# A change to a kernel

A Trainium2 kernel in raw Bass. Each change is traced through the code before it is run; then its result is given, and at the end why.

## The inputs

From the reference program:

~~~python
D_MODEL = 1024
BATCH = 1
SEQ = 512
DEPTH = 1
POOL_WINDOWS = (2, 4, 8, 16)
N_POOL_GROUPS = len(POOL_WINDOWS)
POOL_GROUP_DIM = D_MODEL // 8
POOL_WIDTH = N_POOL_GROUPS * POOL_GROUP_DIM
SSD_WIDTH = D_MODEL
SSD_HEAD_DIM = 64
SSD_HEADS = SSD_WIDTH // SSD_HEAD_DIM
SSD_GROUPS = 2
HEADS_PER_GROUP = SSD_HEADS // SSD_GROUPS
SSD_STATE = 128
SSD_CONV = 4
SSD_CHUNK = 128
CONV_DIM = SSD_WIDTH + 2 * SSD_GROUPS * SSD_STATE
MIX_WIDTH = POOL_WIDTH + SSD_WIDTH
IN_PROJ_DIM = POOL_WIDTH + SSD_WIDTH + CONV_DIM + SSD_HEADS
PEER_HEADS = 8
PEER_TOPK = 16
N_KEYS = 128
N_EXPERTS = N_KEYS * N_KEYS
D_KEY = 256
PEER_BLOCK = 128
N_MOD = 6
EPS = 1e-6
N_META = 16
CHUNK = 64
N_PAD = CHUNK - N_META
GLA_HEADS = 4
GLA_DK = 128
GLA_DV = 256
GLA_KEY = GLA_HEADS * GLA_DK
GLA_VAL = GLA_HEADS * GLA_DV
GATE_RANK = 16
GATE_TAU = 16.0
SSM_WIDTH = D_MODEL
SSM_GROUP = 16
SSM_GROUPS = SSM_WIDTH // SSM_GROUP
SSM_STATE = 64
D_FF = 4 * D_MODEL
Q_END = GLA_KEY
def setup_inputs(seed=0):
    out = dict(first_inputs(seed))
    for name, value in second_inputs(seed + 1).items():
        if name != "x":
            out[name + "_2"] = value
    return out
def setup_inputs(seed=0):
    import zlib
    import numpy as np
    out = dict(_drawn_inputs(seed))
    spreads = {}
    factors = {'norm_mix': 4.142,
     'norm_ffn': 4.466,
     'pool_b': 7.705,
     'conv_b': 4.951,
     'ssd_norm': 5.695,
     'a_re_2': 8.0,
     'b_re_2': 3.555,
     'b_im_2': 3.54,
     'c_re_2': 3.595,
     'c_im_2': 3.537,
     'b_glu_2': 4.681}
    for name, (base, spread) in spreads.items():
        noise = np.random.default_rng([zlib.crc32(name.encode()), seed]).standard_normal(out[name].shape)
        drawn = base * np.exp(spread * noise) if base else spread * noise
        out[name] = __import__('jax').numpy.asarray(drawn.astype(out[name].dtype))
    for name, factor in factors.items():
        out[name] = (out[name] * factor).astype(out[name].dtype)
    return out
~~~

## The kernel

This version passes the check below. Parts that the changes do not touch are left out, as marked.

~~~python
import numpy as np
from contextlib import ExitStack, contextmanager
import concourse.bass as bass
from concourse import mybir
F32 = mybir.dt.float32
F32R = mybir.dt.float32r
BF16 = mybir.dt.bfloat16
U32 = mybir.dt.uint32
ALU = mybir.AluOpType
ACT = mybir.ActivationFunctionType
AX = mybir.AxisListType
P = 128
D, T = 1024, 512
# ... lines 14 to 28 left out
NB = T2 // SB
NBM = META // SB
NBT = NB - NBM
GP = P // S5H
# ... lines 33 to 39 stand in the diff
GCHUNK = 32
NGC = TD // GCHUNK
NGATH = 5
SPB = 8
# ... lines 44 to 52 left out
PAR = {}
# ... lines 54 to 60 left out
TWO_PI = 2.0 * np.pi
MAGIC = 12582912.0
C1 = 6.28125
C2 = float(np.float32(TWO_PI - 6.28125))
PI_IN = 3.1415925
STAGES = {
    "in": (24, 8, 1, T), "out": (8, 12, 1, T), "query": (16, 8, 1, T),
# ... lines 68 to 72 left out
NSLOT, SLOT = 4, 2048
SHARED = {
    "act_events": [("cact", 1), ("sq1", 8), ("rt1", 1), ("h_ready", 8), ("dt_e", 1), ("eacs", 1), ("cdec", 1),
                   ("dte", 1), ("conv_out", 12), ("btok", 2), ("dec_e", 16), ("sq2", 8), ("rt2", 1), ("sq3", 8), ("rt3", 1),
                   ("h2_ready", 8),
                   ("rt5", 1), ("rt4", 1), ("alow", 2), ("ln_e", 1), ("ge1", 1),
                   ("ge2", 1), ("ge3", 1), ("ge4", 1), ("sq6", 4), ("rt6", 4), ("gs", 8),
                   ("rt7", 1), ("e2_set", 1), ("rt9", 1)],
    "act_1": [("sc_set", 16)],
    "act_2": [("gate_e", 1)],
    "act_3": [("slots_T", 3)],
    "act_4": [("vtok", 9), ("s5_S", 8)],
    "act_5": [("o_set", 8), ("s5_y", 8)],
    "pe_events": [("ss1", 1), ("dt_mm", 1), ("btok_mm", 2), ("cb_mm", 2), ("xs_mm", 8), ("st_mm", 6),
                  ("pool_mm", 4), ("ss2", 1), ("ss3", 1), ("ss5", 1), ("ss4", 1), ("alow_mm", 1), ("gate_mm", 4),
                  ("ss6", 4), ("ss7", 1), ("ss8", 1), ("ss9", 1)],
    "pe_1": [("row_mm", 16), ("sc_mm", 4), ("gla_tr", 9)],
    "pe_2": [("diag_mm", 16), ("slots_mm", 1), ("gla_sc", 8)],
    "pe_3": [("yoff_mm", 6), ("e_u", 128), ("gla_o", 8), ("s5_Smm", 8)],
    "pe_4": [("yt_mm", 8), ("e_y", 128), ("gla_st", 8), ("s5_Zmm", 16)],
    "pe_5": [("acol_mm", 1), ("s5_ymm", 8)],
    "dma_1": [("g_stored0", 96), ("T_in", 1024)],
    "dve_events": [("pads", 1), ("xr", 8), ("dt_x", 1), ("a_col", 1), ("conv_acc", 12), ("xdt", 8), ("cbm", 2), ("hst", 6),
                   ("ymix", 8), ("xr2", 8), ("hsplit", 1), ("xf_ready", 8), ("gate_lin", 4), ("gd", 1),
# ... lines 97 to 99 left out
    "dve_1": [("dte_x", 1), ("sc_free", 4), ("ktok", 9)],
    "dve_2": [("xdte", 3), ("mdec", 16), ("gate_x", 1), ("sm", 8)],
    "dve_3": [("yoff", 6), ("sel", 1), ("st", 32)],
    "dve_4": [("ytok", 8), ("b_hot", 96), ("s5_w", 8)],
# ... lines 104 to 120 left out
    def base(self, name):
        return PLACE.get(name, (name, 0))[1]
FREE = "free"
class Turn:
    def __init__(self, eng, sems, own):
        self.eng, self.sems, self.own = eng, sems, own
        self.base, self.k, self.per, self.i = {}, {}, {}, None
# ... lines 128 to 143 left out
    def wait(self, sem, value):
        self.eng.wait_ge(self.sems[sem], self.sems.base(sem) + value)
    @contextmanager
    def loop(self, n, **per):
        with self.eng.Fori(0, n) as i:
# ... lines 149 to 154 left out
def build(nc, io):
    ctx = ExitStack()
    with ctx:
        def sb(name, shape, dt=F32):
            return ctx.enter_context(nc.sbuf_tensor(name, shape, dt))
        S = Sems(nc, ctx)
# ... lines 161 to 173 left out
        RING = 0
        X = NSLOT * SLOT
        XW = KT * T2
        H = X + XW
        R0 = H + XW
        def reg(off, n, parts=P):
            return A[0:parts, off:off + n]
# ... lines 181 to 194 left out
        def bank(b, w=512, parts=P):
            return PS[0:parts, b * 512:b * 512 + w]
# ... lines 197 to 225 left out
        HST = X
        BTOK = X + 3072
        ADA = POOLU
        CACT = YMIX
        HHI, HLO = R0, R0 + KT * TD
        DHI, UHI = HLO + KT * TD, HLO + KT * TD + 2048
        ACTB = UHI + 2048
# ... lines 233 to 238 stand in the diff
        assert OH + 2048 <= ARENA
        IDXD, IDXU, GSP, DOT, WSP = (X + 128 * n for n in range(5))
        I1T, I2T, GT = (X + 640 + TD * n for n in range(3))
        WB = X + 640
        HS = WB + 4 * TD
        PV = HS + 1024
        PUI = PV + 256
        PIF = PUI + 256
# ... lines 247 to 250 left out
        STG = CAND, PV + 1152
        assert STG[1] + 4096 <= R0 and SELX + 4 * 384 <= R0
        GB = 2
        OA, OB = UHI, UHI + GB * 512
        GATH = PV
# ... lines 256 to 258 left out
        YTOKS, XRES = DHI, ACTB
        oh16, tf16, ix16, io16 = (nc.alloc_sbuf_tensor_at(f"look_{n}", [P, w_], BF16, offset=at + 4 * (OH + o_))
                                  for n, w_, o_ in (("oh", 2048, 0), ("tf", 256, 1024), ("ix", 256, 1152), ("io", 128, 1280)))
        draw = lambda r: RING + r * SLOT + 1024
        uraw = lambda r: RING + r * SLOT
        wa = lambda b: WB + 2 * TD * b
        wh = lambda b: WB + 2 * TD * b + TD
        for o_, n_, size_ in ((HHI, 2 * KT * TD, TD), (DHI, 4096, 1024), (WB, 4 * TD, TD)):
# ... lines 267 to 285 left out
        WW, CS, SSB, S2, MSK = (X + n for n in (0, 1024, 2080, 3136, 3664))
        assert MSK + 528 <= X + XW
# ... lines 288 to 293 left out
        LR = S5A + 192 + 576
        LI, LMG = LR + 576, LR + 1152
        T5 = LR + 1728
        ANG = T5 + 1056
        BBP = ANG + 1056
        VT = BBP + 256
        assert VT + 1152 <= UHI + 2048
        TAB = POOLU
        WT, V9A, V9B, WWD, KALL, CSD = (TAB + n for n in (0, 1152, 2304, 3456, 5504, 7552))
        assert CSD + 2 * 1056 <= ARENA
# ... lines 304 to 327 left out
        units, tiles, arr = {}, {}, {}
# ... lines 329 to 358 left out
        def split_products(pe, name, rhs):
            nt, kt, parts, w = STAGES[name]
            with pe.Fori(0, nt // 4) as i:
                for j in range(4):
                    for p in range(parts):
# ... lines 364 to 366 left out
                        if p == 0:
                            pe.wait_ge(S["bank_free"], S.base("bank_free") + i * 4 + (tiles[name] + j + 1))
# ... lines 369 to 385 left out
        def load_stage(sp, name):
# ... lines 387 to 390 left out
            if first:
                for k in range(KT):
                    sp.dma_start(reg(X + k * T, T), io["xT"][k * P:(k + 1) * P, :]).then_inc(S[f"x_in{k}"], 16)
# ... lines 394 to 419 left out
        def far_tile(pe, name, v, src, k0, k1, ready=None):
            nt, kt, parts, w = STAGES[name]
            s = v % NSLOT
            if k0 == 0:
                pe.wait_ge(S[f"w_in{s}"], S.base(f"w_in{s}") + 16 * (arr[name][s] + v // NSLOT + 1))
                pe.wait_ge(S["bank_free"], S.base("bank_free") + tiles[name] + v + 1)
# ... lines 426 to 432 left out
        def stage_products(pe, name, rhs):
            nt, kt, parts, w = STAGES[name]
            cols = [(0, w)] if w <= 512 else [(0, w // 2), (w // 2, w // 2)]
            with pe.Fori(0, nt // 4) as i:
                for j in range(4):
                    for p in range(parts):
# ... lines 439 to 441 left out
                        if p == 0:
                            pe.wait_ge(S["bank_free"], S.base("bank_free") + i * 4 + (tiles[name] + j + 1))
# ... lines 444 to 457 left out
        def ev(tn, name, first):
            tn.base["bank_free"] = 4 + tiles[name] + first
        TAB_W = {"out": {4: 0, 6: 1}, "query": {1: 2, 3: 3, 6: 4, 8: 5, 11: 6, 13: 7}}
        TAB_K = {"out": {5: 0, 7: 1}, "query": {2: 2, 4: 3, 7: 4, 9: 5, 12: 6, 14: 7}}
# ... lines 462 to 487 left out
        def _(sp):
            load_stage(sp, "in")
            load_stage(sp, "out")
            load_stage(sp, "query")
            def load_down(n):
                if n >= NSLOT:
                    sp.wait_ge(S["e_u"], S.base("e_u") + n - 3)
                sp.dma_start(reg(draw(n % NSLOT), 1024), io["down"][n]).then_inc(S[f"down_in{n % NSLOT}"], 16)
# ... lines 496 to 504 left out
            sp.wait_ge(S["unit_done"], S.base("unit_done") + units["query"])
            for n in range(NSLOT):
                load_down(n)
            sp.wait_ge(S["unit_done"], S.base("unit_done") + units["query"] + 16)
            for n in range(NSLOT):
                load_up(n)
            for n in range(NSLOT, EB + NSLOT):
                load_down(n)
# ... lines 513 to 525 stand in the diff
                load_up(NSLOT + q)
                if q % 4 == 3 and q // 4 + 2 < NKEY // 4:
                    load_gates(q // 4 + 2)
                if q == 110:
# ... lines 530 to 551 left out
            sp.wait_ge(S["bank_free"], S.base("bank_free") + 4 + tiles["in2"] + 20)
# ... lines 553 to 602 left out
            sp.dma_start(A[:, X:X + XW].rearrange("p (k t) -> p k t", k=KT)[:, :, META:T2],
                         io["spill"].rearrange("p (k t) -> p k t", k=KT)).then_inc(S["x_back"], 16)
            load_split(sp, ("glu", "out2", "ff1a", "ff2a", "ff1b", "ff2b"))
            for k in range(KT):
                sp.wait_ge(S["h_end"], S.base("h_end") + k + 1)
                sp.dma_start(io["out"][k * P:(k + 1) * P, :], tok1(X + k * T2)).then_inc(S["stored"], 16)
            sp.wait_ge(S["stored"], S.base("stored") + 16 * KT)
        @block.gpsimd
        def _(pool):
# ... lines 612 to 621 left out
            with pool.Fori(1, 6) as i:
# ... lines 623 to 629 left out
            def store_tables(u):
# ... lines 631 to 637 left out
                pool.wait_ge(S["s5_cs"], S.base("s5_cs") + 2 * u + 2)
                pool.dma_start(io["s5cs"][u], reg(CSD + b * 1056, 1056)).then_inc(S[st], 16)
# ... lines 640 to 642 left out
            pool.dma_start(reg(X, KT * T).rearrange("p (k t) -> p k t", k=KT), io["xT"].rearrange("(k p) t -> p k t", p=P))\
# ... lines 644 to 647 left out
            store_tables(0)
            store_tables(1)
            pool.wait_ge(S["h2_ready"], S.base("h2_ready") + 8)
            pool.dma_start(reg(KEYS, 2048), io["keys"]).then_inc(S["keys_in"], 16)
# ... lines 652 to 658 stand in the diff
                pool.wait_ge(S["d_hi"], S.base("d_hi") + n + 1)
                nc.gpsimd.tensor_tensor(rr(draw(n % NSLOT), 1024, "l"), reg(draw(n % NSLOT), 1024),
                                        rr(DHI + (n % 2) * 1024, 1024).bitcast(F32), ALU.subtract)\
                    .then_inc(S["d_loA"], 1)
# ... lines 663 to 676 left out
            pool.dma_start(A[:, X:X + XW].rearrange("p (k t) -> p k t", k=KT)[:, :, 0:META],
# ... lines 678 to 684 left out
            def lows(q, n):
                if n >= NSLOT:
                    with pool.Fori(0, n // NSLOT) as i:
# ... lines 688 to 694 left out
            pool.dma_start(io["spill"].rearrange("p (k t) -> p k t", k=KT),
                           A[:, X:X + XW].rearrange("p (k t) -> p k t", k=KT)[:, :, META:T2]).then_inc(S["x_spilled"], 16)
            lows(4, SPLITS - 4)
        @block.scalar
        def _(act):
# ... lines 700 to 702 left out
            def act_(out, in_, f, sem=None, **kw):
                do(sc.activation(out, in_, f, **kw), sem)
            def norm_root(out, src_bank, sem, scale=1.0 / D):
                act_(out, src_bank, ACT.Sqrt, sem, scale=scale, bias=EPS)
            wait("c_in", 16)
            act_(reg(CACT, D), reg(CACT, D), ACT.Silu, "cact")
            for k in range(KT):
                wait(f"x_in{k}", 16)
                act_(reg(H + k * T, T), reg(X + k * T, T), ACT.Square, "~sq1")
            act_(tick[:, 7:8], reg(CACT, 1), ACT.Sqrt, scale=0.0, bias=1.0)
# ... lines 713 to 716 left out
            def modulated(shift0, sem, done):
                for k in range(KT):
                    wait(sem, k + 1)
                    h = reg(H + k * T, T)
                    act_(h, h, ACT.Identity, "~" + done, scale=gsc[:, k:k + 1], bias=mod[:, shift0 + k:shift0 + k + 1])
            modulated(0, "xr", "h_ready")
            wait("pads", 1)
            def conv_in(m):
                wait("unit_done", m + 1)
                act_(reg(XRAW + m * XRW + 4, T), bank(in_bank(m)), ACT.Copy, "~bank_free")
                wait("bank_free", 4 + m + 1)
                act_(reg(CONV + m * T, T), reg(XRAW + m * XRW + 1, T), ACT.Copy, "~conv_0",
                     scale=par[:, PAR["conv_w"][0] + 4 * m:PAR["conv_w"][0] + 4 * m + 1])
# ... lines 730 to 741 left out
            def decay(h):
                wait("row_mm", h + 1)
# ... lines 744 to 746 left out
                for c in range(NCH):
                    act_(reg(m + c * P, P), bank(h % 2)[:, c * P:(c + 1) * P], ACT.Relu, FREE if c < 3 else None, scale=-1.0,
                         bias=acol[:, c * 16 + h:c * 16 + h + 1])
                act_(reg(m, T), reg(m, T), ACT.Exp, "~dec_e", scale=-1.0)
# ... lines 751 to 753 left out
            act_(dt_t, dtx, ACT.Abs)
            act_(dt_t, dt_t, ACT.Exp, scale=-1.0)
# ... lines 756 to 773 left out
            act_(reg(BTOK, 512), bank(4), ACT.Copy, "~btok")
            act_(reg(BTOK + 512, 512), bank(5), ACT.Copy, "~btok")
# ... lines 776 to 808 left out
            act_(mag8, reg(AR5, 64), ACT.Exp, "s5_e", scale=float(SB))
            act_(reg(SN1, 64), reg(SN1, 64), ACT.Sin, "s5_e")
            act_(reg(CS1, 64), reg(CS1, 64), ACT.Sin, "s5_e")
            wait("s5_x", 2)
            act_(reg(LMG, 576), reg(LMG, 576), ACT.Exp, "s5_e")
            act_(reg(LR, 576), reg(LR, 576), ACT.Sin, "s5_e")
            act_(reg(LI, 576), reg(LI, 576), ACT.Sin, "s5_e")
            def set_W(u):
                if u >= 2:
                    wait(f"s5_st{u % 2}", 64 * (u // 2))
                wait("s5_Wmm", u + 1)
                for h in range(2):
# ... lines 821 to 828 stand in the diff
                    act_(reg(KALL + u % 2 * 1024 + h * 512, 512, S5H), bank(1 + 2 * h, 512, S5H), ACT.Copy, "~s5_K")
            def x1_square(k):
                wait("bank_free", 4 + tiles["out"] + k + 1)
                act_(reg(H + k * T, T), reg(X + k * T, T), ACT.Square, "~sq3")
# ... lines 833 to 842 left out
            x1_square(6)
            x1_square(7)
            act_(tick[:, 7:8], tick[:, 7:8], ACT.Sqrt)
# ... lines 846 to 854 stand in the diff
                if v in TAB_K["query"]:
                    set_K(TAB_K["query"][v])
            for n in range(2):
                wait(f"s5_st{n}", 256)
            def hi_d(n):
                wait(f"down_in{n % NSLOT}", 16 * (n // NSLOT + 1))
                if n >= 2:
                    wait("e_u", n - 1)
                act_(rr(DHI + (n % 2) * 1024, 1024), reg(draw(n % NSLOT), 1024), ACT.Copy, "~d_hi")
            def hi_u(n):
                wait(f"up_in{n % NSLOT}", 16 * (n // NSLOT + 1))
                if n >= 2:
                    wait("e_y", n - 1)
                act_(rr(UHI + (n % 2) * 1024, 1024), reg(uraw(n % NSLOT), 1024), ACT.Copy, "~u_hi")
# ... lines 869 to 884 stand in the diff
                        wait("sc_free", tb + 1)
                gelu(n)
            for n in range(EB):
                if n:
                    hi_d(n + 1)
                gelu_early(n)
            hi_d(EB + 1)
# ... lines 892 to 895 left out
            for n, at_ in enumerate((I1T, I2T, GT)):
                act_(reg(at_, TD), bank(n, TD), ACT.Copy, "~slots_T")
            tn.base["g_evac"] = GB
            for c in range(NGC):
                if c >= 2:
                    wait(f"g_stored{c % 2}", 16 * (c // 2))
                stg = reg(STG[c % 2], GCHUNK * P).rearrange("p (j t) -> p t j", j=P)
                with tn.loop(8 // GB, g_evac=GB) as i:
                    for u_ in range(GB):
# ... lines 905 to 916 stand in the diff
                if EA + q + 1 < NKEY:
                    hi_d(EA + q + 1)
                if q + 1 < NKEY:
                    hi_u(q + 1)
                if EA + q < NKEY:
                    wait("e_w", q + 1)
                    gelu(EA + q)
# ... lines 924 to 928 left out
            for n in range(2 * DT):
                b = n % DT * 2 + n // DT
                act_(reg(YTOKS + (b // 2) * 1024 + (b % 2) * 512, 512), bank(b), ACT.Copy, "~y_set")
            act_(tick[:, 7:8], con("sgn"), ACT.Sqrt, bias=1.0)
            for k in range(KT):
                wait("xf_ready", k + 1)
                act_(reg(SQ5 + k * T, T), reg(YACC + k * T, T), ACT.Square, "~sq5", scale=g_sq[:, k:k + 1])
            wait("meta_in", 16)
            act_(reg(SQM, KT * META).rearrange("p (k t) -> p k t", k=KT),
                 reg(X, XW).rearrange("p (k t) -> p k t", k=KT)[:, :, 0:META], ACT.Square, "~sqm")
            weights_hi(tn, "in2q", None, 0)
            wait("ss5", 1)
            act_(RS[:, META:T2], bank(7), ACT.Sqrt, "~rt5", scale=1.0 / D, bias=EPS * EPS)
            wait("ssm", 1)
            act_(RS[:, 0:META], bank(5, META), ACT.Sqrt, "~rtm", scale=1.0 / D, bias=EPS)
            for k in range(KT):
                act_(reg(SQ4 + k * T, T), reg(YACC + k * T, T), ACT.Square, "~sq4")
            for k in range(KT):
                wait("xn_f", k + 1)
                act_(rr(XH1 + k * T2, T2, "p"), reg(XN + k * T2, T2), ACT.Copy, "~xn_hi")
            act_(rr(WAH, P, "w"), w16[:, P:2 * P], ACT.Copy, "wa_hi")
# ... lines 950 to 953 left out
            for v in range(4):
                wait("unit_done", units["in2q"] + v + 1)
                act_(tok1(PQ + v * T2), bank(2 * v), ACT.Copy, "~bank_free")
                weights_hi(tn, "in2q", None, v + 2)
                if v == 0:
                    wait("alow_mm", 1)
                    for h in range(2):
                        act_(A[0:16, EE + h * 264:EE + (h + 1) * 264], bank(1 + 2 * h, 264, 16), ACT.Copy, "~alow")
            E4, L4 = reg(EE, 4 * T2), reg(LA, 4 * T2)
            wait("gate_lin", 4)
            act_(E4, L4, ACT.Abs)
            act_(E4, E4, ACT.Exp, scale=-1.0)
            act_(E4, E4, ACT.Ln, "ln_e", bias=1.0)
            ev(tn, "in2", 0)
            evacuate(tn, "in2", 0, 4, lambda j, i: act_(
                halves(A[:, bass.ds(i * (4 * T2) + (PK + j * T2), T2)]), pair(j), ACT.Copy, "bank_free"), True)
            wait("gd", 1)
            act_(E4, L4, ACT.Exp, "ge1")
            for m in range(8):
                wait("unit_done", units["in2"] + 4 + m + 1)
                act_(halves(reg(PVV + m * T2, T2)), pair(m % 4), ACT.Copy, "bank_free")
                weights_hi(tn, "in2", None, m + 6)
                if m == 1:
                    wait("gq", 1)
                    act_(E4, L4, ACT.Exp, "ge2", scale=-1.0)
# ... lines 979 to 996 left out
            for s in range(32):
# ... lines 998 to 1005 left out
                if s in GLA_A:
                    c = GLA_A[s]
                    L = GCH[c][1]
                    wait("gla_tr", c + 1)
# ... lines 1010 to 1109 left out
        def _(pe):
            mm = nc.tensor.matmul
# ... lines 1112 to 1125 left out
            def drained(name):
                pe.wait_ge(S["bank_free"], S.base("bank_free") + 4 + tiles[name] + STAGES[name][0])
# ... lines 1128 to 1138 left out
            def ssd_row(h):
# ... lines 1140 to 1144 left out
                last.then_inc(S["row_mm"], 1)
# ... lines 1146 to 1164 left out
            def pool_mix(g):
                pe.wait_ge(S["pooled"], S.base("pooled") + g + 1)
                pe.wait_ge(S["pool_out"], S.base("pool_out") + g)
                mm(bank(7), reg(PWT + g * P, P), reg(YMIX + g * T, T), start=True, stop=True).then_inc(S["pool_mm"], 1)
# ... lines 1169 to 1183 left out
            for v in range(1, 12):
                in_part(pe, v, 0, KT)
                if v == 4:
                    pe.wait_ge(S["a_col"], S.base("a_col") + 1)
                    mm(bank(5)[:, 0:64], causal, a_col, start=True, stop=True)
                    mm(bank(5)[:, 64:128], ones, a_col, start=True, stop=True).then_inc(S["acol_mm"], 1)
# ... lines 1190 to 1290 left out
            def table_K(u):
# ... lines 1292 to 1294 left out
                for g in range(GP):
                    last = mm(bank(1 + g // 4 * 2, 512, 16)[:, (g % 4) * P:(g % 4 + 1) * P],
# ... lines 1297 to 1305 left out
            for v in range(4, 8):
                far_tile(pe, "out", v, YMIX, 0, 12)
                tables_after("out", v)
                if v == 6:
                    for k in range(4):
# ... lines 1311 to 1336 stand in the diff
                    a_, b_ = ((hi, HHI), (hi, HLO), (raw, HHI))[n]
                    w__ = rr(a_ + k * P, P, "l" if a_ == raw else "e")
                    last = mm(bank(b, TD), w__, rr(b_ + k * TD, TD), start=(j == 0), stop=(j == 23))
                if j1 == 24:
                    last.then_inc(S["e_u"], 1)
            def down_unit(raw, hi, b):
                down_part(raw, hi, b, 0, 24)
            def up_unit(b, hi, lo, first=False, final=False):
                for tt_ in range(DT):
                    for n, (w__, x__) in enumerate(((wh(b), hi), (wa(b), hi), (wh(b), lo))):
                        for hf in range(2):
                            last = mm(bank(2 * tt_ + hf), rr(w__ + tt_ * P, P), rr(x__ + hf * 512, 512),
                                      start=(first and n == 0), stop=(final and n == 2))
                last.then_inc(S["e_y"], 1)
            with pe.Fori(0, EB // NSLOT) as i:
                for r in range(NSLOT):
                    pe.wait_ge(S["d_loA"], S.base("d_loA") + i * NSLOT + (r + 1))
                    pe.wait_ge(S["e_g"], S.base("e_g") + i * NSLOT + (r + 1))
                    down_unit(draw(r), DHI + (r % 2) * 1024, 6 + r % 2)
            pe.wait_ge(S["sel"], S.base("sel") + 1)
            for n in range(3):
                for tt_ in range(DT):
# ... lines 1359 to 1377 stand in the diff
                pe.wait_ge(S["e_g"], S.base("e_g") + i * NSLOT + (EA + r + 1))
                down_unit(draw(r), DHI + (r % 2) * 1024, 6 + r % 2)
                pe.wait_ge(S["u_lo"], S.base("u_lo") + i * NSLOT + (r + 1))
# ... lines 1381 to 1384 left out
            with pe.Fori(1, ED // NSLOT) as i:
                for r in range(NSLOT):
                    both(i, r)
            with pe.Fori(0, EA // NSLOT - 1) as i:
# ... lines 1389 to 1405 left out
            for k in range(KT):
                pe.wait_ge(S["sq5"], S.base("sq5") + k + 1)
                last = mm(bank(7), ones, reg(SQ5 + k * T, T), start=(k == 0), stop=(k == 7))
# ... lines 1409 to 1411 left out
            for k in range(KT):
                last = mm(bank(5, META), ones, reg(SQM + k * META, META), start=(k == 0), stop=(k == 7))
            last.then_inc(S["ssm"], 1)
            for k in range(KT):
                pe.wait_ge(S["sq4"], S.base("sq4") + k + 1)
                last = mm(bank(3), ones, reg(SQ4 + k * T, T), start=(k == 0), stop=(k == 7))
# ... lines 1418 to 1420 left out
            def q_tile(v):
                hi, lo = hi_lo(v)
                pe.wait_ge(S["l_lo"], S.base("l_lo") + su["in2q"] + v + 1)
                pe.wait_ge(S["bank_free"], S.base("bank_free") + tiles["in2q"] + v + 1)
                for k in range(KT):
                    if v == 0:
                        pe.wait_ge(S["xn_split"], S.base("xn_split") + k + 1)
                    for n, (w__, x_) in enumerate(((hi, xh1(k)), (hi, xl(k)), (lo, xh1(k)))):
                        last = mm(bank(2 * v), rr(w__ + k * P, P, "l"), x_[:, META:T2], start=(k == 0 and n == 0),
                                  stop=(k == 7 and n == 2))
                last.then_inc(S["unit_done"], 1)
            def gate_heads(m):
                for n in (m, m + 1):
                    b = 5 if n % 2 == 0 else 1
                    for h in range(2):
                        last = mm(bank(b + 2 * h, 264), A[0:16, GUP + n * P:GUP + (n + 1) * P],
# ... lines 1437 to 1441 left out
            for h in range(2):
                for k in range(KT):
                    for n, (w__, x_) in enumerate(((WAH, xh1(k)), (WAH, xl(k)), (WAL, xh1(k)))):
                        last = mm(bank(1 + 2 * h, 264, 16), rr(w__, P, "w")[:, k * 16:(k + 1) * 16],
# ... lines 1446 to 1459 left out
            def half_unit(name, v, hf, rhs):
                hi, lo = hi_lo(v)
                if hf == 0:
                    pe.wait_ge(S["l_lo"], S.base("l_lo") + su[name] + v + 1)
                    pe.wait_ge(S["bank_free"], S.base("bank_free") + tiles[name] + v + 3)
# ... lines 1465 to 1471 left out
            def gla_a(c):
# ... lines 1473 to 1481 left out
                last.then_inc(S["gla_tr"], 1)
# ... lines 1483 to 1555 left out
            for s in range(32):
                name, v = half_stage(s)
                if s == 16:
                    pe.wait_ge(S["o_split"], S.base("o_split") + 1)
                    pe.wait_ge(S["bank_free"], S.base("bank_free") + 4 + tiles["ogla"])
# ... lines 1561 to 1585 left out
            def split_tile(name, t, rhs, ready=None):
                parts = STAGES[name][2]
                for p in range(parts):
# ... lines 1589 to 1593 left out
                    elif p == 0:
                        pe.wait_ge(S["bank_free"], S.base("bank_free") + tiles[name] + t + 1)
# ... lines 1596 to 1634 left out
        def _(dve):
# ... lines 1636 to 1640 left out
            def ts(out, a, s1, s2, op0, op1=None, sem=None):
                do(v.tensor_scalar(out, a, s1, s2, op0, op1) if op1 is not None else
                   v.tensor_scalar(out, a, s1, s2, op0), sem)
# ... lines 1644 to 1648 left out
            v.memset(tick[:, 1:2], 0.0).then_inc(S["g_mm"], GB)
            v.memset(tick[:, 2:3], 0.0).then_inc(S["g_evac"], GB)
            v.memset(tick[:, 3:4], 0.0).then_inc(S["e_g"], 2)
# ... lines 1652 to 1654 left out
            def mod_row(n):
                wait(f"ada_in{n % 8}", 16 * (n // 8 + 1))
                do(v.tensor_tensor_reduce(out=reg(CACT + 1024, D), in0=reg(ADA + (n % 8) * 1024, D), in1=reg(CACT, D),
                                          scale=1.0, scalar=0.0, op0=ALU.mult, op1=ALU.add,
# ... lines 1659 to 1663 left out
            ts(g_sq, g_sq, EPS, None, ALU.add, sem="g_sq")
# ... lines 1665 to 1671 left out
            def scaled_x(sem):
                for k in range(KT):
                    tt(reg(H + k * T, T), reg(X + k * T, T), RS[:, 0:T], ALU.mult, "~" + sem)
# ... lines 1675 to 1824 left out
            def reduced(x, t, n, sem=None):
                ts(t, x, 1.0 / TWO_PI, MAGIC, ALU.mult, ALU.add)
                ts(t, t, MAGIC, None, ALU.subtract)
                stt(x, t, -C1, x, ALU.mult, ALU.add)
                stt(x, t, -C2, x, ALU.mult, ALU.add)
                ts(x, x, -PI_IN, PI_IN, ALU.max, ALU.min, sem)
# ... lines 1831 to 1838 left out
            ts(t0_, t0_, MAGIC, None, ALU.subtract)
            stt(r(TH5), t0_, -C1, r(TH5), ALU.mult, ALU.add)
            stt(r(TH5), t0_, -C2, r(TH5), ALU.mult, ALU.add)
            ts(r(SN1), r(TH5), -PI_IN, PI_IN, ALU.max, ALU.min)
            ts(r(CS1), r(TH5), np.pi / 2, None, ALU.add)
            reduced(r(CS1), t0_, 64)
            ts(r(PH5), r(TH5), float(SB), None, ALU.mult)
            reduced(r(PH5), t0_, 64)
# ... lines 1847 to 1851 left out
            ts(reg(LR, 576), reg(LI, 576), np.pi / 2, None, ALU.add)
            reduced(reg(LI, 576), reg(T5, 576), 576)
            reduced(reg(LR, 576), reg(T5, 576), 576)
            do(v.memset(tick[:, 4:5], 0.0), "s5_x")
            wait("s5_e", 5)
            a1, a2, a3 = reg(T5, 64), reg(T5 + 64, 64), reg(T5 + 128, 64)
            tt(a1, r(MG1), r(CS1), ALU.mult)
            ts(a1, a1, 1.0, None, ALU.subtract)
# ... lines 1860 to 1878 left out
            ts(reg(QB, 1024), reg(QB, 1024), con("sgn"), None, ALU.mult)
            ts(reg(PC, 1024), reg(PC, 1024), con("nsgn"), None, ALU.mult)
            ts(reg(QC, 1024), reg(QC, 1024), -1.0, None, ALU.mult)
# ... lines 1882 to 1903 left out
            def s5_tables(u):
# ... lines 1905 to 1907 left out
                outer(gsh(VT, SB + 1), part(u, LI, 72), part(u, QC, 128), SB + 1)
                tt(reg(v9, 1152), reg(v9, 1152), reg(VT, 1152), ALU.add, "~s5_V9")
                if u:
# ... lines 1911 to 1918 stand in the diff
                x_ = reg(X + n * T, T)
                stt(x_, bank(far_bank(n)), mod[:, 16 + n:17 + n], x_, ALU.mult, ALU.add,
                    "~bank_free" if n < 7 else "bank_free")
# ... lines 1922 to 1939 left out
            def top16(rows, vals, idx, sem):
                def each(f, sem=None):
                    for n, s in enumerate(rows):
                        v0, v1 = reg(vals + n * 16, 8), reg(vals + n * 16 + 8, 8)
                        u0, u1 = (reg(idx + n * 16 + m, 8).bitcast(U32) for m in (0, 8))
                        do(f(s, v0, v1, u0, u1), sem if n == len(rows) - 1 else FREE)
                each(lambda s, v0, v1, u0, u1: v.max(v0, s))
                each(lambda s, v0, v1, u0, u1: v.max_index(u0, v0, s))
                each(lambda s, v0, v1, u0, u1: v.match_replace(s, v0, s, -3.0e38))
                each(lambda s, v0, v1, u0, u1: v.max(v1, s))
                each(lambda s, v0, v1, u0, u1: v.max_index(u1, v1, s), sem)
            wait("h2_ready", 8)
            for k in range(KT):
                do(v.tensor_copy(rr(HHI + k * TD, TD), reg(H + k * T + T0, TD)), FREE if k < KT - 1 else None)
            for k in range(KT):
                tt(rr(HLO + k * TD, TD), reg(H + k * T + T0, TD), rr(HHI + k * TD, TD).bitcast(F32), ALU.subtract,
                   "hsplit" if k == KT - 1 else FREE)
            wait("spilled", 16)
            V4 = reg(PV, 256).rearrange("p (h x k) -> p h x k", h=PH, x=2)
# ... lines 1959 to 1966 stand in the diff
                do(v.tensor_copy(ix16[:, :].rearrange("p (x r h) -> p h x r", x=2, r=TOPK),
                                 reg(PUI, 256).bitcast(U32).rearrange("p (h x r) -> p h x r", h=PH, x=2)))
                cand = reg(CAND, PH * NCAND).rearrange("p (h x) -> p h x", h=PH)
                tt(cand[:, :, 0:64].rearrange("p h (a b) -> p h a b", a=4),
# ... lines 1971 to 1975 left out
                top16([reg(CAND + h * NCAND, NCAND) for h in range(PH)], TV, TU, None)
# ... lines 1977 to 1986 left out
                ts(bf, af, 4.0, 48.0, ALU.mult, ALU.add)
# ... lines 1988 to 2005 left out
            do(v.tensor_reduce(gsum, g4, AX.X, ALU.add))
# ... lines 2007 to 2009 left out
            stt(reg(TF, 128), i1s, float(NKEY), i2s, ALU.mult, ALU.add, FREE)
            stt(reg(TF + 128, 128), i2s, float(NKEY), i1s, ALU.mult, ALU.add)
# ... lines 2012 to 2014 left out
            with tn.loop(TD // 4 // GB, b_hot=GB) as i:
                for u_ in range(GB):
                    wait("g_mm", i * GB + (u_ + 1))
                    tt(three(OA + u_ * 512, 4, P), bc(con("iota").unsqueeze(1), [P, 4, P]),
                       bc(A[:, bass.ds(i * (4 * GB) + (I1T + 4 * u_), 4)].unsqueeze(2), [P, 4, P]), ALU.is_equal, FREE)
                    for t in range(4):
                        ts(reg(OB + u_ * 512 + t * P, P), con("iota"), A[:, bass.ds(i * (4 * GB) + (I2T + 4 * u_ + t), 1)],
                           A[:, bass.ds(i * (4 * GB) + (GT + 4 * u_ + t), 1)], ALU.is_equal, ALU.mult,
                           "~b_hot" if t == 3 else FREE)
            def low_d(n):
                wait("d_hi", n + 1)
                tt(rr(draw(n % NSLOT), 1024, "l"), reg(draw(n % NSLOT), 1024), rr(DHI + (n % 2) * 1024, 1024).bitcast(F32),
# ... lines 2027 to 2031 left out
            def weigh(n):
# ... lines 2033 to 2037 left out
                wait("e_g", 2 + n + 1)
                a3 = reg(ACTB + n % EA * TD, TD).rearrange("p (c t) -> p c t", c=NGC)
# ... lines 2040 to 2126 left out
            for h in range(GLH):
                wait("gate_mm", h + 1)
                b = 5 if h % 2 == 0 else 1
                ts(reg(LA + h * T2, 264), bank(b, 264), pr("b_gate", h), None, ALU.add, sem=FREE)
# ... lines 2131 to 2146 left out
            scale = float(P) ** -0.5
            wait("bank_free", 4 + tiles["in2"] + 4)
# ... lines 2149 to 2165 left out
            for c, (t0, L) in enumerate(GCH):
                wait("gla_tr", c + 1)
# ... lines 2168 to 2184 left out
            def norm_o(s):
# ... lines 2186 to 2193 left out
                if s in (8, 9):
                    if s == 8:
                        wait("bank_free", 4 + tiles["r"] + 8)
# ... lines 2197 to 2238 left out
            tn.base["bank_free"] = 4 + tiles["ogla"]
# ... lines 2240 to 2258 left out
            for m in range(8):
                wait("bank_free", 4 + tiles["glu"] + 2 * m + 2)
# ... lines 2261 to 2287 left out
            for half in "ab":
                with tn.loop(4, dve_own=8, ff_split=4) as i:
                    for j in range(4):
                        wait("bank_free", i * 4 + (5 + tiles["ff1" + half] + j))
# ... lines 2292 to 2407 left out
~~~

## The check

Each version is built for the chip and then run in the instruction-level simulator with its race detector on. The run must end, and the outputs must be finite and agree with the reference within bounds. A version can fail by a data race, a semaphore race, a deadlock, NaN or inf, wrong values, a read of memory that it has not written, or a refusal by the build. The simulator fills memory that was never written with NaN and refuses most reads of bytes that still belong to an earlier tile.

## Change 1, to the kernel above

~~~diff
--- before.py
+++ after.py
@@ -33,7 +33,7 @@
 T0 = P
 TD = T - T0
 DT = TD // P
-EB, EG = 40, 8
+EB, EG = 44, 4
 EA = EB + EG
 NCAND = 4 * 16 + 12 * 4
 ED = NKEY - EA
@@ -233,6 +233,8 @@
         QT = ACTB
         KEYS = QT + 16 * T
         SC = KEYS + 2048
+        SC0 = X
+        score = lambda i: SC + i * 2048 if i else SC0
         assert SC + 4 * 2048 == ACTB + EA * TD
         CAND = ACTB + EA * TD
         OH = CAND + 2048
@@ -513,13 +515,12 @@
             for c in range(NGC):
                 sp.wait_ge(S["g_evac"], S.base("g_evac") + GB + 8 * (c + 1))
                 sp.dma_start(io["gates"][c], reg(STG[c % 2], GCHUNK * P)).then_inc(S[f"g_stored{c % 2}"], 16)
-                for n in range(EG):
-                    if 8 * c < 12 * (n + 1) <= 8 * (c + 1):
-                        load_down(EB + NSLOT + n)
             sp.wait_ge(S["g_stored0"], S.base("g_stored0") + 16 * (NGC // 2))
             sp.wait_ge(S["g_stored1"], S.base("g_stored1") + 16 * (NGC // 2))
             load_gates(0)
             load_gates(1)
+            for n in range(EB + NSLOT, EA + NSLOT):
+                load_down(n)
             for q in range(NKEY - NSLOT):
                 if EA + NSLOT + q < NKEY:
                     load_down(EA + NSLOT + q)
@@ -652,7 +653,7 @@
             pool.dma_start(io["spill"], reg(X, KT * T)).then_inc(S["spilled"], 16)
             for u in range(2, 8):
                 store_tables(u)
-            LOOK = {11: 1, 23: 2, 36: 3}
+            LOOK = {8: 1, 20: 2, 32: 3}
             for n in range(EA):
                 if n in LOOK:
                     pool.wait_ge(S["looked"], S.base("looked") + LOOK[n])
@@ -821,8 +822,9 @@
                     act_(reg(WWD + u % 2 * 1024 + h * 512, 512), bank(1 + 2 * h), ACT.Copy, "~s5_W")
             def set_cs(u):
                 wait("s5_ang", u + 1)
-                for h in range(2):
-                    act_(reg(CSD + u % 2 * 1056 + h * 528, 528), reg(ANG + h * 528, 528), ACT.Sin, "~s5_cs")
+                act_(reg(CSD + u % 2 * 1056 + 528, 528), reg(ANG + 528, 528), ACT.Sin, "~s5_cs")
+                act_(reg(ANG, 528), reg(ANG + 528, 528), ACT.Abs)
+                act_(reg(CSD + u % 2 * 1056, 528), reg(ANG, 528), ACT.Sin, "~s5_cs", scale=-1.0, bias=float(np.pi / 2))
             def set_K(u):
                 wait("s5_Kmm", u + 1)
                 for h in range(2):
@@ -846,9 +848,15 @@
             wait("ss3", 1)
             norm_root(RS[:, 0:T], bank(7), "rt3")
             modulated(24, "xr2", "h2_ready")
+            def score_0(g):
+                wait("spilled", 16)
+                wait("s0_mm", g + 1)
+                act_(reg(SC0 + g * 512, 512), bank(5 + 2 * (g % 2)), ACT.Copy, "~s0_set")
             for v in range(16):
                 wait("unit_done", units["query"] + v + 1)
                 act_(reg(QT + v * T, T), bank(far_bank(v)), ACT.Copy, "~bank_free")
+                if v and v % 4 == 0:
+                    score_0(v // 4 - 1)
                 if v in TAB_W["query"]:
                     set_W(TAB_W["query"][v])
                     set_cs(TAB_W["query"][v])
@@ -869,16 +877,16 @@
             def gelu(n):
                 wait("e_u", n + 1)
                 act_(reg(ACTB + n % EA * TD, TD), bank(6 + n % 2, TD), ACT.Gelu, "~e_g")
+            score_0(3)
             hi_d(0)
             hi_d(1)
-            wait("spilled", 16)
             wait("hs_mm", 1)
             for b in range(2):
                 act_(reg(HS + b * 512, 512), bank(4 + b), ACT.Copy, "~hs_set")
-            for tb in range(4):
-                wait("sc_mm", tb + 1)
+            for tb in range(1, 4):
+                wait("sc_mm", tb)
                 for b in range(4):
-                    act_(reg(SC + tb * 2048 + b * 512, 512), bank(4 * (tb % 2) + b), ACT.Copy, "~sc_set")
+                    act_(reg(score(tb) + b * 512, 512), bank(4 * ((tb - 1) % 2) + b), ACT.Copy, "~sc_set")
             def gelu_early(n):
                 for tb in range(4):
                     if (n + 1) * TD > SC - ACTB + 2048 * tb >= n * TD:
@@ -905,12 +913,10 @@
                         wait("g_mm", i * GB + (GB + c * 8 + u_ + 1))
                         act_(stg[:, bass.ds(i * (4 * GB) + 4 * u_, 4), :],
                              bank(u_).rearrange("p (t j) -> p t j", t=4), ACT.Copy, "g_evac")
-                for n in range(EG):
-                    if 8 * c < 12 * (n + 1) <= 8 * (c + 1):
-                        gelu_early(EB + n)
-                        if n < EG - 2:
-                            hi_d(EB + n + 2)
-            hi_d(EA)
+            for n in range(EB, EA):
+                gelu_early(n)
+                if n < EA - 1:
+                    hi_d(n + 2)
             wait("g_mm", GB + TD // 4)
             hi_u(0)
             for q in range(NKEY):
@@ -1311,26 +1317,39 @@
                         square_tok(H, 7, "sq3", k, "ss3")
             for k in range(4, 8):
                 square_tok(H, 7, "sq3", k, "ss3")
+            def score_0(hh):
+                if hh == 0:
+                    pe.wait_ge(S["keys_in"], S.base("keys_in") + 16)
+                if hh % 4 == 0 and hh >= 8:
+                    pe.wait_ge(S["s0_set"], S.base("s0_set") + hh // 4 - 1)
+                pe.wait_ge(S["bank_free"], S.base("bank_free") + 4 + tiles["query"] + hh + 1)
+                last = mm(bank(5 + 2 * (hh // 4 % 2))[:, (hh % 4) * P:(hh % 4 + 1) * P], reg(QT + hh * T, P),
+                          reg(KEYS + hh * P, P), start=True, stop=True)
+                if hh % 4 == 3:
+                    last.then_inc(S["s0_mm"], 1)
             for v in range(16):
                 far_tile(pe, "query", v, H, 0, KT, (lambda k: w_("h2_ready", k + 1)) if v == 0 else None)
                 tables_after("query", v)
+                if v:
+                    score_0(v - 1)
+            score_0(15)
             drained("query")
             pe.wait_ge(S["s5_K"], S.base("s5_K") + 16)
-            pe.wait_ge(S["keys_in"], S.base("keys_in") + 16)
             pe.wait_ge(S["hsplit"], S.base("hsplit") + 1)
+            pe.wait_ge(S["s0_set"], S.base("s0_set") + 4)
             for k in range(KT):
                 last = T_(bank(4 + k // 4)[:, (k % 4) * P:(k % 4 + 1) * P], reg(H + k * T, P), P)
             last.then_inc(S["hs_mm"], 1)
-            for tb in range(4):
-                if tb >= 1:
+            for tb in range(1, 4):
+                if tb == 2:
                     pe.wait_ge(S["hs_set"], S.base("hs_set") + 2)
-                if tb >= 2:
-                    pe.wait_ge(S["sc_set"], S.base("sc_set") + 4 * (tb - 1))
+                if tb == 3:
+                    pe.wait_ge(S["sc_set"], S.base("sc_set") + 4)
                 for hh in range(16):
-                    last = mm(bank(4 * (tb % 2) + hh // 4)[:, (hh % 4) * P:(hh % 4 + 1) * P],
+                    last = mm(bank(4 * ((tb - 1) % 2) + hh // 4)[:, (hh % 4) * P:(hh % 4 + 1) * P],
                               reg(QT + hh * T + tb * P, P), reg(KEYS + hh * P, P), start=True, stop=True)
                 last.then_inc(S["sc_mm"], 1)
-            pe.wait_ge(S["sc_set"], S.base("sc_set") + 16)
+            pe.wait_ge(S["sc_set"], S.base("sc_set") + 12)
             def down_part(raw, hi, b, j0, j1):
                 for j in range(j0, j1):
                     k, n = j // 3, j % 3
@@ -1359,19 +1378,18 @@
                     last = T_(bank(n)[:, tt_ * P:(tt_ + 1) * P], reg(SELX + (tt_ + 1) * 384 + n * P, P), P)
             last.then_inc(S["slots_mm"], 1)
             pe.wait_ge(S["slots_T"], S.base("slots_T") + 3)
-            with pe.Fori(0, EG // NSLOT) as i:
-                for x in range(12 * NSLOT):
-                    r, u_ = x // 12, x % GB
-                    pe.wait_ge(S["b_hot"], S.base("b_hot") + i * (12 * NSLOT) + (x + 1))
-                    pe.wait_ge(S["g_evac"], S.base("g_evac") + i * (12 * NSLOT) + (x + 1))
+            with pe.Fori(0, TD // 4 // GB) as i:
+                for u_ in range(GB):
+                    pe.wait_ge(S["b_hot"], S.base("b_hot") + i * GB + (u_ + 1))
+                    pe.wait_ge(S["g_evac"], S.base("g_evac") + i * GB + (u_ + 1))
                     for t in range(4):
                         last = mm(bank(u_)[:, t * P:(t + 1) * P], reg(OA + u_ * 512 + t * P, P),
                                   reg(OB + u_ * 512 + t * P, P), start=True, stop=True)
                     last.then_inc(S["g_mm"], 1)
-                    if x % 12 == 0:
-                        pe.wait_ge(S["d_loA"], S.base("d_loA") + i * NSLOT + (EB + r + 1))
-                        pe.wait_ge(S["e_g"], S.base("e_g") + i * NSLOT + (EB + r + 1))
-                    down_part(draw(r), DHI + (r % 2) * 1024, 6 + r % 2, x % 12 * 2, x % 12 * 2 + 2)
+            for r in range(EG):
+                pe.wait_ge(S["d_loA"], S.base("d_loA") + EB + r + 1)
+                pe.wait_ge(S["e_g"], S.base("e_g") + EB + r + 1)
+                down_unit(draw(r), DHI + (r % 2) * 1024, 6 + r % 2)
             pe.wait_ge(S["g_evac"], S.base("g_evac") + TD // 4 + GB)
             def both(i, r, first=False):
                 pe.wait_ge(S["d_loB"], S.base("d_loB") + i * NSLOT + (r + 1))
@@ -1911,8 +1929,7 @@
                     wait("s5_cs", 2 * u)
                 tt(three(ANG + 528, GP, NB), bc(con("cidx").unsqueeze(1), [P, GP, NB]),
                    bc(reg(PH5 + u * GP, GP).unsqueeze(2), [P, GP, NB]), ALU.mult)
-                ts(reg(ANG, 528), reg(ANG + 528, 528), np.pi / 2, None, ALU.add)
-                reduced(reg(ANG, 1056), reg(T5, 1056), 1056, "s5_ang")
+                reduced(reg(ANG + 528, 528), reg(T5, 528), 528, "s5_ang")
             def out_tile(n):
                 wait("unit_done", units["out"] + n + 1)
                 wait("x_again", 16)
@@ -1959,8 +1976,14 @@
             oh = oh16[:, :].rearrange("p (k r h) -> p k r h", k=TOPK, r=TOPK)
             for i in range(4):
                 sg = reg(SELX + i * 384, 128), reg(SELX + i * 384 + 128, 128), reg(SELX + i * 384 + 256, 128)
-                wait("sc_set", i * 4 + 4)
-                top16([reg(SC + i * 2048 + hh * P, P) for hh in range(16)], PV, PUI, "sc_free")
+                if i:
+                    wait("sc_set", i * 4)
+                    top16([reg(score(i) + hh * P, P) for hh in range(16)], PV, PUI, "sc_free")
+                else:
+                    wait("s0_set", 2)
+                    top16([reg(score(0) + hh * P, P) for hh in range(8)], PV, PUI, None)
+                    wait("s0_set", 4)
+                    top16([reg(score(0) + hh * P, P) for hh in range(8, 16)], PV + 128, PUI + 128, "sc_free")
                 if i == 0:
                     do(v.tensor_copy(io16[:, :].rearrange("p (r h) -> p r h", r=TOPK),
                                      bc(con("iota16").unsqueeze(2), [P, TOPK, PH])))
~~~

### Trace

1. Hunks in order.
- Constants: `EB, EG` go from 40, 8 to 44, 4; `EA` stays 48.
- Addresses: `SC0 = X` and `score(i)`. Score tile 0 moves to X..X+2047; tiles 1 to 3 stay at `SC + i * 2048`.
- sp: the interleaved `load_down(EB + NSLOT + n)` goes; downs 48 to 51 now load after `load_gates(1)`.
- pool: `LOOK` keys become 8, 20, 32.
- ACT `set_cs`: the cosine is computed as sin(pi/2 - |a|), writing ANG.
- ACT: new `score_0(g)` with `s0_mm` and `s0_set`, banks 5 and 7. `sc_mm` is waited three times and `sc_set` counts 12.
- ACT: gelus 44 to 47 move after the gate-chunk loop.
- PE: new `score_0(hh)`; the `tb` loop runs 1 to 3; `sc_set` wait becomes 12.
- PE: the gate loop becomes 48 trips of 2, then four down units.
- DVE: `reduced` runs on 528 columns; top16 is split for tile 0.

2. EB and EG. PE's early `Fori(0, 11)` covers units 0 to 43. ACT runs `hi_d(0..44)`, `gelu_early(0..43)`, then `hi_d(45)`. sp's early loop loads 4 to 47, so `hi_d(45)` has its data. `load_down(48)` waits for `e_u` 45, which is unit 44. Unit 44 needs `d_loA` 45 and `e_g` 45; with the two initial increments, that means gelu 42. After g chunks finish, ACT's gelu 44 waits for `e_u` 45, then runs `hi_d(46)`; gelu 45, `hi_d(47)`; gelu 46, `hi_d(48)`. Down 48 needs only `e_u` 45 plus the gate stores and `load_gates(0)`, `load_gates(1)`. The body of `load_gates` is left out. No cycle appears in the printed lines.

3. Can an early gelu overwrite live scores? The assertion gives SC = ACTB + 10240, and tile 3 begins at ACTB + 16384. Gelu 42 writes 16128..16511, so the test holds for tb = 3 and it waits for `sc_free` 4. Gelu 0 covers QT, which PE has finished reading: PE waits for `sc_set` 12 before any down unit. The four `sc_free` increments remain: the second half of tile 0 gives one and tiles 1 to 3 give three.

4. SC0 at X. ACT waits for `spilled` 16 before writing, so the pool's DMA read of x1 is complete. DVE's `scaled_x("xr2")` also read X; ACT's `modulated(24, "xr2", ...)` waited on it for all eight k. HS is X + 640 + 1536 = X + 2176, beyond the end of SC0 at X + 2048. PV is X + 3200. Could PV writes hit SC0? No. IDX tables overlap SC0 but are DVE's own products after selection; some of those lines are left out.

5. New `score_0` on PE. After far tile v it handles head v-1, having waited for `bank_free` of tile v-1, which follows ACT's copy into QT. At hh = 3 it increments `s0_mm` to 1. ACT at v = 4 evacuates tile 4, then waits for `s0_mm` 1, which PE gives after far tile 4 and its tables. At hh = 8 bank 5 is reused behind `s0_set` 1, at hh = 12 bank 7 behind 2. ACT sets the first at v = 4 and the second at v = 8; at v = 8 it needs `s0_mm` 2 from hh = 7, issued after far tile 8. No circle closes. Each matmul has start and stop true, so clearing has-written bits under a neighbour destroys no sum. The exact `far_bank` map is left out.

6. Bank handover after it. The H transposes use banks 4 and 5 after `s0_set` 4, tb = 1 uses banks 0 to 3 after `drained("query")` and `s5_K`, tb = 2 uses 4 to 7 after `hs_set` 2, and tb = 3 uses 0 to 3 after `sc_set` 4. ACT's waits are `sc_mm` 1, 2, 3. DVE waits for `sc_set` 4, 8, 12. These agree locally.

7. `set_cs`. DVE leaves a reduced angle a in ANG + 528. ACT takes its sine, puts |a| in ANG, and evaluates sin(pi/2 - |a|), which equals cos(a) and whose argument stays within [-pi/2, pi/2]. Two `s5_cs` increments per u remain, and DVE's next write of ANG + 528 is behind `s5_cs` 2u. The float bias of pi/2 is handed straight to the activation by `act_`, as EPS is in norms.

8. Gate loop. TD // 4 // GB = 48 trips of two, giving 96 `g_mm`, matching `b_hot` 96 and ACT's 12 chunks of 8. The first trip waits for `b_hot` 1 and `g_evac` 1, the latter met by the two initial increments; the last waits for 96 and 96. Fine.

9. Shared semaphore totals. Which events changed count? `sc_set` falls from 16 to 12, but `"act_1": [("sc_set", 16)]` has no later tenant. `sc_mm` falls from 4 to 3: the only printed increment is now under `for tb in range(1, 4)`. Its entry is `"pe_1": [("row_mm", 16), ("sc_mm", 4), ("gla_tr", 9)]`, and no hunk edits it. `base(name)` takes the second field of PLACE, and every wait on a shared counter adds it. The filling of PLACE is left out, but the declared counts can only serve to start each event after its predecessors: row_mm at 0, sc_mm at 16, gla_tr at 20.

10. Run pe_1. After 16 `row_mm` it holds 16. After tb = 1, 2, 3 it holds 17, 18, 19, and ACT's waits for 17 to 19 pass. Nothing raises it to 20. In the GLA phase `gla_a(0)` increments to 20, while ACT's and DVE's `wait("gla_tr", 1)` ask for 21. Chunk c gives 20 + c; its wait asks for 21 + c. The last, c = 8, gives 28 and the wait is for 29. Even if PE ran ahead through all nine, DVE's loop over GCH would never get past `wait("gla_tr", 9)`. If PE needs ktok or vtok of an earlier chunk first, it stalls sooner. Being one late, the waits are stricter than required, so no early read arises from them.

11. Other tenants of shared counters: `sc_free` 4, `b_hot` 96, `e_u` 128, `slots_mm` 1 keep their totals, and so does `s5_cs`. `s0_mm` and `s0_set` are not listed in the printed tables; `PLACE.get(name, (name, 0))` gives an unlisted name its own counter at base 0.

12. Weighing: local ordering of the new scores holds, and the hidden address lines are only unknowns. The certain fault is pe_1 one increment short, leaving the ninth `gla_tr` wait unmet on every schedule. Forecast: the run stops in the GLA phase with ACT and DVE waiting on `gla_tr`, a deadlock.

Verdict before the run: it deadlocks (chance of passing: 5 in 100).

### Result

The version failed with a data race.

~~~text
RaceCondition: Single-core race (core 0)
WRITE(arena_49) without proper synchronization with prior op READ(arena_49) which is PE instruction #843, but this WRITE is only synchronized with PE instructions through #842.
Prior Instruction I-7238 :  PE Matmult wait:S[s0_set]>=4 out=[dt.float32@psum_set+2048:[[4096, 128], [1, 128]]] in=[dt.float32@cst_set:[[1391, 128], [1, 128]], dt.float32@arena_49_set+12416:[[49408, 128], [1, 128]]] start_tensor_calc=True stop_tensor_calc=True is_transpose=True tile_size=(128, 128) tile_position=(0, 0) 
Current Instruction I-13424 : DVE TensorScalarPtr out=[dt.uint32@arena_49_set+12416:[[49408, 128], [1, 128]]] in=[dt.uint32@arena_49_set+12288:[[49408, 128], [1, 128]], 4] op0=AluOpType.logical_shift_right reverse0=False op1=AluOpType.bypass reverse1=False apply_transpose=False is_tensor_scalar_addr=False is_scalar_tensor_tensor=False is_tensor_tensor_scan=False negate_second_output=False 
~~~

## Trying a fix

The prior READ is PE #843, the first H transpose, which waits for `s0_set` 4 and reads H = 12416 (8192 + 8 * 528). The current WRITE is DVE's shift into 12416, likely scratch of tile 0's selection. Before the change DVE waited for `sc_set` 4, which ACT raised only after its `hs_mm` wait. `wait("s0_set", 4)` replaces that, and ACT raises it before the transposes, so DVE is ordered only through #842. DVE must learn that all eight transposes ended. `hs_mm` on their last says so; waiting after tile 0's second `top16` suffices, since `top16` writes only PV, PUI and the scores. The same change left `sc_mm` declared 4 for three increments, found in steps 9 and 10, and `sc_set` 16 for twelve; both counts are mended.

~~~diff
--- before.py
+++ after.py
@@ -79,5 +79,5 @@
                    ("ge2", 1), ("ge3", 1), ("ge4", 1), ("sq6", 4), ("rt6", 4), ("gs", 8),
                    ("rt7", 1), ("e2_set", 1), ("rt9", 1)],
-    "act_1": [("sc_set", 16)],
+    "act_1": [("sc_set", 12)],
     "act_2": [("gate_e", 1)],
     "act_3": [("slots_T", 3)],
@@ -87,5 +87,5 @@
                   ("pool_mm", 4), ("ss2", 1), ("ss3", 1), ("ss5", 1), ("ss4", 1), ("alow_mm", 1), ("gate_mm", 4),
                   ("ss6", 4), ("ss7", 1), ("ss8", 1), ("ss9", 1)],
-    "pe_1": [("row_mm", 16), ("sc_mm", 4), ("gla_tr", 9)],
+    "pe_1": [("row_mm", 16), ("sc_mm", 3), ("gla_tr", 9)],
     "pe_2": [("diag_mm", 16), ("slots_mm", 1), ("gla_sc", 8)],
     "pe_3": [("yoff_mm", 6), ("e_u", 128), ("gla_o", 8), ("s5_Smm", 8)],
@@ -1985,4 +1985,5 @@
                     wait("s0_set", 4)
                     top16([reg(score(0) + hh * P, P) for hh in range(8, 16)], PV + 128, PUI + 128, "sc_free")
+                    wait("hs_mm", 1)
                 if i == 0:
                     do(v.tensor_copy(io16[:, :].rearrange("p (r h) -> p r h", r=TOPK),
~~~

DVE's later writes over H now follow the last transpose, and PE completes them in order. The transposes need `s0_set`, `s5_K`, `hsplit` and earlier query work, none of which follows the new DVE wait, so no cycle arises. With `sc_mm` at 3, `gla_tr` should start at 19 and its ninth wait be met. The remaining risk is another order lost with the earlier start of selection, in the left-out selection or lookup lines, or the moved loads. Chance of passing: 77 in 100.

The patched version passed the check.

The passing run confirms that DVE's `wait("hs_mm", 1)` cures the race: it orders the part of tile 0's selection that follows its two `top16` calls on the scores after all eight transposes, while those two calls may still overlap them. `("sc_mm", 3)` was not tested alone, so the `gla_tr` hang stays unshown. `("sc_set", 12)` corrects a count with no later tenant in its printed entry. The first cause marks as likely what the 12416 words are for. The patched version was not run on a chip.

## Why change 1 failed

By the message and the Trainium skill's big-picture page, engines run unsynchronised, so an overwrite must be ordered after the other engine's read. Before the change the transposes preceded the tile 0 score matmuls on PE, so `sc_mm` 1, and `sc_set` behind it, covered them. PE may read `H` in time, but no semaphore guarantees it; a late transpose would feed wrong values to `HS`.

The trace in hindsight. Step 6 went wrong: "DVE waits for `sc_set` 4, 8, 12. These agree locally." It checked the banks and counts of the handover, but not what DVE's old wait had also proved about the transposes of `H`. Of DVE's selection writes, step 4 asked only whether they hit `SC0`, and it passed over the `IDX` tables as DVE's own products, without asking which other engine still reads the words that DVE's scratch covers.

The printed assertion `STG[1] + 4096 <= R0 and SELX + 4 * 384 <= R0` bounds these buffers by `R0`, not by `H`. `STG[1]` is `PV + 1152` = 12544, already above 12416. The diff shows both sides waiting for `s0_set` 4, with the transposes after it.

Steps 9 to 12 called the `pe_1` shortfall the certain fault and forecast that the run would stop there. The race comes earlier, so the hang was not run. The arithmetic is sound if bases follow the declared counts. The patched version does not have this mismatch, as it declares `("sc_mm", 3)`.

To carry over. When work is moved ahead of another block on an engine's queue, list everything a consumer's old wait proved finished, including reads of memory that the consumer's scratch overlaps, and check that the new wait still covers each item.
